# A change to a kernel

A Trainium2 kernel in raw Bass. Each change is traced through the code before it is run; then its result is given, and at the end why.

## The inputs

From the reference program:

~~~python
D_MODEL = 1024
BATCH = 1
SEQ = 512
DEPTH = 1
SSM_CH = 16
D_SSM = 512
SSM_GROUPS = D_SSM // SSM_CH
SSM_STATE = 64
N_HEADS = 8
HEAD_DIM = 64
D_ATTN = N_HEADS * HEAD_DIM
D_MIX = D_SSM + D_ATTN
IDX_HEADS = 8
IDX_DIM = 64
TOPK_MAX = 256
Q_BLOCK = 128
D_FF = 2816
CONV_W = 3
ROPE_THETA = 10000.0
EPS = 1e-6
D_IN_PROJ = D_SSM + 3 * D_ATTN + IDX_HEADS * IDX_DIM + IDX_DIM + IDX_HEADS
kernel_name = "hymba_s5_dsa_convffn_adaln"
~~~

The reference program's inputs, by name, type and shape:

~~~text
x: float32 [1, 512, 1024]
c: float32 [1, 1024]
positions: int32 [1, 512]
w_ada: float32 [1, 1024, 6144]
b_ada: float32 [1, 6144]
norm_mix: float32 [1, 1024]
w_in: float32 [1, 1024, 2632]
ssm_log_dt: float32 [1, 32]
ssm_a_re: float32 [1, 32, 64]
ssm_a_im: float32 [1, 32, 64]
ssm_b_re: float32 [1, 32, 64, 16]
ssm_b_im: float32 [1, 32, 64, 16]
ssm_c_re: float32 [1, 32, 16, 64]
ssm_c_im: float32 [1, 32, 16, 64]
ssm_d: float32 [1, 512]
ssm_w_glu: float32 [1, 512, 512]
ssm_b_glu: float32 [1, 512]
q_norm: float32 [1, 64]
k_norm: float32 [1, 64]
out_norm_ssm: float32 [1, 512]
out_norm_attn: float32 [1, 512]
w_out: float32 [1, 1024, 1024]
norm_ffn: float32 [1, 1024]
w_up: float32 [1, 1024, 5632]
conv_w: float32 [1, 3, 5632]
conv_b: float32 [1, 5632]
w_down: float32 [1, 2816, 1024]
~~~

## The kernel

This version passes the check below. Parts that the changes do not touch are left out, as marked.

~~~python
import math
from contextlib import ExitStack
import numpy as np
import concourse.bass as bass
from concourse import mybir
F32 = mybir.dt.float32
F32R = mybir.dt.float32r
I32 = mybir.dt.int32
ALU = mybir.AluOpType
ACT = mybir.ActivationFunctionType
AX = mybir.AxisListType.X
P = 128
SEQ, D_MODEL = 512, 1024
# ... lines 14 to 22 left out
TOPK = min(256, SEQ // 4)
D_FF, CONV_W = 2816, 3
FT = D_FF // P
UPS = FT // 2
EPS = 1e-6
ARENA = 30120
UNIT = 2048
TAIL = HD + HEADS
ATT_SCALE = 1.0 / math.sqrt(HD)
WI_SCALE = HEADS ** -0.5 * HD ** -0.5
MAGIC = 12582912.0
RSQRT_GUESS = 1597463007.0
TAKEN = -3.4028234663852886e38
FUTURE = -3.0e38
MASK = -1.0e30
def parts(x, bits, n):
    out = []
    for _ in range(n - 1):
        e = math.frexp(x)[1] - bits
        out.append(math.ldexp(float(round(math.ldexp(x, -e))), e))
        x -= out[-1]
    return out + [float(np.float32(x))]
TWO_PI = parts(2 * math.pi, 8, 4)
LN2 = parts(math.log(2.0), 12, 2)
U_QI, U_K, U_Q, U_U, U_V, U_GLU, U_OUT = 0, 2, 4, 6, 8, 10, 11
U_UP = U_OUT + 4
U_DOWN = U_UP + 2 * UPS
UNITS = U_DOWN + FT // 2
ADA_DVE = (8, 6)
X_BANKS = (6, 7, 4)
COLS = {U_U: 0, U_Q: 512, U_K: 1024, U_V: 1536, U_QI: 2048}
ATT_UNITS = TT * HEADS
S5_AT = {0: ("values", 2, 0), 1: ("values", 3, 0), 2: ("V", 0, 0), 3: ("V", 0, 1), 4: ("V", 1, 0), 5: ("V", 1, 1),
         6: ("u", 0, 0), 7: ("lags", 0, 0), 10: ("lags", 1, 0), 11: ("states", 0, 0), 12: ("u", 1, 0), 13: ("states", 1, 0),
         14: ("y", 0, 0), 15: ("y", 1, 0), 18: ("g", 0, 0), 20: ("g", 1, 0),
         21: ("glu", 0, 0), 22: ("glu", 1, 0), 23: ("glu", 2, 0), 24: ("glu", 3, 0)}
LAST_Y = 15
S5_LAST_G = 21
GELU_AT = {17: 0, 20: 1}
ADA_STEPS = {21: 1, 22: 1, 23: 1, 24: 3, 25: 2, 26: 2, 27: 2}
GATE2_AT = {1: (0, 1, 2), 2: (0,), 3: (0, 1, 2), 4: (0,)}
GATE2_SUM = 8
SQUARE_AT = {20: (0,), 22: (1,), 24: (4,), 25: (5,), 26: (6,), 27: (7,), 28: (2,)}
ROUNDS = {**{i: 2 for i in range(8)}, **{i: 4 for i in range(8, 12)}, 16: 3, 17: 3, 18: 2, 19: 1, 20: 2, 21: 2, 22: 2, 23: 1}
def top_k_rounds(i):
    t = i // HEADS + 1
    return ((t,),) * ROUNDS.get(i, 0), ((t,) if i < 24 and i % HEADS == 7 else ())
KEEP_BUSY = (*range(8, 24, 2), 28, 30)
OUT_BANK = ((4, 6, 7, 5), (0, 1, 2, 3))
LOGITS = 3
LO_DVE = U_GLU
def layer(nc, x, c, positions, w_ada, b_ada, norm_mix, w_in, ssm_log_dt, ssm_a_re, ssm_a_im, ssm_b_re,
          ssm_b_im, ssm_c_re, ssm_c_im, ssm_d, ssm_w_glu, ssm_b_glu, q_norm, k_norm, out_norm_ssm,
          out_norm_attn, w_out, norm_ffn, w_up, conv_w, conv_b, w_down, inv_freq, out):
    u_dram = nc.dram_tensor("u_dram", (SEQ, 512), F32, kind="Internal").ap()
    y_dram = nc.dram_tensor("y_dram", (SEQ, 512), F32, kind="Internal").ap()
    lag_dram = nc.dram_tensor("lag_dram", (CH, GROUPS, 2 * CHUNK - 1, CH), F32, kind="Internal").ap()
    with ExitStack() as ctx:
        def sb(name, shape, dt=F32, stack=ctx):
            return stack.enter_context(nc.sbuf_tensor(name, shape, dt))
        def sem(name):
            return ctx.enter_context(nc.semaphore(name))
        bank = [ctx.enter_context(nc.psum_tensor(f"bank{i}", [P, 512], F32)) for i in range(8)]
        xh = sb("xh", [P, TT, D_MODEL])
        w_raw = sb("w_raw", [P, 2, UNIT])
        w_hi = sb("w_hi", [P, 2, UNIT], F32R)
        w_lo = sb("w_lo", [P, 2, UNIT], F32R)
        ident = sb("ident", [P, P])
        ones = sb("ones", [P, P])
        vec_cols = sb("vec_cols", [P, 296])
        c_col = sb("c_col", [P, 3, KD])
        mod_cols = sb("mod_cols", [P, 6, KD])
        mod_pre = sb("mod_pre", [P, 2, KD])
        silu_c = c_col[:, 1, :]
        scale1, shift1, gate1, shift2, scale2, gate2 = (mod_cols[:, i, :] for i in range(6))
        wi = sb("wi", [P, TT, HEADS])
        stat = sb("stat", [P, 640])
        up32 = sb("up32", [P, 2, 512])
        act_in = ExitStack()
        act_hi = sb("act_hi", [P, KD, SEQ], F32R, act_in)
        act_lo = sb("act_lo", [P, KD, SEQ], F32R, act_in)
        act_in.close()
        s5_mem = sb("s5_mem", [P, 8192])
        mixer = ExitStack()
        arena = sb("arena", [P, ARENA], stack=mixer)
        def cut(a, *shape):
            n = math.prod(shape)
            assert a + n <= ARENA
            v = arena[:, a:a + n]
            names = "abcd"[:len(shape)]
            if len(shape) == 1:
                return v
            return v.rearrange(f"p ({' '.join(names)}) -> p {' '.join(names)}",
                               **{k: s for k, s in zip(names, shape)})
        KEYS = [P * (t + 1) for t in range(TT)]
# ... lines 118 to 140 left out
        gate1_row, gate2_row = cut(13056, D_MODEL), cut(26024, D_MODEL)
# ... lines 142 to 164 left out
        c_rows = xh[:, 0:2, :].rearrange("p t n -> p (t n)")[:, 0:1024].rearrange(
# ... lines 166 to 170 left out
        chunk_rows = xh[0:NCH, :, :].rearrange("c a n -> c (a n)")
        chunk_in = chunk_rows.rearrange("c (i n) -> c i n", i=CHUNK)
        group_in = xh[NCH:2 * NCH, :, :].rearrange("c a n -> c (a n)").rearrange("c (g m) -> c g m", g=GROUPS)
        hn = cut(16384, TT, D_MODEL)
# ... lines 175 to 202 left out
        ss_h, rstd_h = stat[:, 384:392], stat[:, 424:428]
# ... lines 204 to 211 left out
        S = {n: sem(n) for n in (
# ... lines 213 to 216 left out
            "x_t_read", "act_in_ready", "raw_loaded0", "raw_loaded1", "hi_ready", "lo_ready", "weights_used",
# ... lines 218 to 222 left out
            "gate2_ready", "bb_ready", "index_hi_ready", "rstd_h_ready", "mod2_ready", "hn_t", "hn_even",
# ... lines 224 to 228 left out
            "mix_t_read", "mix_in", "out_mm", "h_ready", "ss_h_ready", "hn_ready", "mlp_in", "up_mm",
# ... lines 230 to 232 left out
            "gate1_sum", "gate1_read", "bb_zero", "x_zero", "s5_bb_ready", "v_mm", "gate1_row", "gate2_row",
        )}
        def slot(n):
            return (n + 1) % 2
        def unit_view(buf, n, *shape):
            k, m = shape
            return buf[:, slot(n), 0:k * m].rearrange("p (k m) -> p k m", k=k)
# ... lines 240 to 270 left out
        def _(sp):
            def load(dst, src, s):
                sp.dma_start(dst, src).then_inc(S[s], 16)
            def unit(n, dst, src):
                if n >= 2:
                    sp.wait_ge(S["lo_ready"], n - 1)
                sp.dma_start(dst, src).then_inc(S[f"raw_loaded{slot(n)}"], 16)
            load(c_col[:, 0, :], c.rearrange("a (p k) -> p (a k)", p=P), "c_loaded")
            for t in range(TT):
                load(xh[:, t, :], x[0, t * P:(t + 1) * P, :], "x_loaded")
# ... lines 281 to 345 left out
            load(gate1_row, b_ada[0, 2048:3072].partition_broadcast(P), "gate1_row")
# ... lines 347 to 349 left out
            for t in range(TT):
                load(xh[:, t, :], x[0, t * P:(t + 1) * P, :], "x_again")
# ... lines 352 to 360 left out
            def up_units(j):
                for kh in range(2):
                    sp.wait_ge(S["lo_ready"], j * 2 + (U_UP + kh - 1))
                    for s in range(2):
                        sp.dma_start(w_raw[:, slot(U_UP + kh), :].rearrange("p (k s n) -> p k s n", k=4, s=2)[:, :, s, :],
                                     w_up_k[:, 4 * kh:4 * kh + 4, s, bass.ds(j * 256, 256)]
                                     ).then_inc(S[f"raw_loaded{slot(U_UP + kh)}"], 16)
# ... lines 368 to 374 left out
            with sp.Fori(0, FT // 2 - 1, 2) as j:
                for i in range(2):
                    sp.wait_ge(S["lo_ready"], j + (U_DOWN + i - 1))
                    for k in range(2):
                        sp.dma_start(w_raw[:, slot(U_DOWN + i), 1024 * k:1024 * k + 1024],
                                     w_down[0][bass.ds(j * 256 + (256 * i + P * k), P), :]
                                     ).then_inc(S[f"raw_loaded{slot(U_DOWN + i)}"], 16)
            sp.wait_ge(S["lo_ready"], UNITS - 2)
            for k in range(2):
                sp.dma_start(w_raw[:, slot(UNITS - 1), 1024 * k:1024 * k + 1024],
                             w_down[0, (FT - 2 + k) * P:(FT - 1 + k) * P, :]
                             ).then_inc(S[f"raw_loaded{slot(UNITS - 1)}"], 16)
            out_rows = out[0].rearrange("(t p) n -> p t n", p=P)
            for t in range(TT):
                for nb in range(2):
                    sp.wait_ge(S["sum_ready"], 2 * t + nb + 1)
                    sp.dma_start(out_rows[:, t, 512 * nb:512 * nb + 512], xh[:, t, 512 * nb:512 * nb + 512]
                                 ).then_inc(S["stored"], 16)
            sp.wait_ge(S["stored"], 16 * 2 * TT)
        def raw_count(n):
            total = 0
            for i in range(n % 2, n + 1, 2):
                total += 2 if i >= U_UP else 1
            return 16 * total
        @block.gpsimd
        def _(pool):
# ... lines 401 to 406 left out
            def lo(slot, width=UNIT):
                nc.gpsimd.tensor_tensor(w_lo[:, slot, 0:width], w_raw[:, slot, 0:width],
                                        w_hi[:, slot, 0:width].bitcast(F32), ALU.subtract).then_inc(S["lo_ready"], 1)
            nc.gpsimd.memset(s5_mem[:, 0:2048], 0.0).then_inc(S["zero_ready"], 1)
            link(nc.gpsimd.memset(ident[:], 0.0))
            nc.gpsimd.affine_select(out=ident[:], in_=ident[:], compare_op=ALU.not_equal, fill=1.0, base=0,
# ... lines 413 to 513 left out
                G.tensor_tensor(s5_bb[:, 1], s5_b[:, 0], by_channel(cf_i), ALU.mult)
                link(G.tensor_tensor(bb_part[1], s5_b[:, 1], by_channel(cf_r), ALU.mult))
                G.tensor_tensor(s5_bb[:, 0], s5_bb[:, 0], bb_part[0], ALU.subtract)
                G.tensor_tensor(s5_bb[:, 1], s5_bb[:, 1], bb_part[1], ALU.add).then_inc(S["s5_bb_ready"], 1)
                square(ur, ui, cos_t, sin_t)
                square(w3, w4, ur, ui)
                square(ur, ui, w3, w4)
                link(G.tensor_tensor(r8, mag, mag, ALU.mult))
                link(G.tensor_tensor(r8, r8, r8, ALU.mult))
                G.tensor_tensor(power_neg, power[:, 1, 1:, :], power[:, 1, 1:, :], ALU.subtract)
                link(G.tensor_tensor(r8, r8, r8, ALU.mult))
                G.tensor_tensor(power_neg, power_neg, power[:, 1, 1:, :], ALU.subtract).then_inc(S["s5_params"], 1)
            def s5_diagonals():
                mask = s5_p[0:2 * CH, 2]
                pool.wait_ge(S["d_loaded"], 32)
                pool.wait_ge(S["s5_bb_ready"], 1)
                link(G.tensor_tensor(mask, ident[0:2 * CH, 0:CH], ident[0:2 * CH, CH:2 * CH], ALU.add))
                for q in range(2):
                    hp = slice(64 * q, 64 * q + 64)
                    link(G.tensor_copy(bb_diag[hp, :, :, CH * q:CH * q + CH], s5_bb[hp]))
                G.tensor_tensor(d_eye, d_eye, mask.unsqueeze(1).broadcast_to([2 * CH, GP, CH]), ALU.mult
                                ).then_inc(S["bb_ready"], 1)
                pool.wait_ge(S["bb_ready"], 1)
            s5_rest()
            for n in (1, 2, 4, 8):
                turn_step(n)
            s5_diagonals()
            future(1)
            turn_step(16)
            future(2)
            turn_step(32)
            future(3)
            pool.wait_ge(S["turn_ready"], 1)
            pool.wait_ge(S["vt_ready"], 1)
            for part in range(3):
                source_of_v(G, link, 1, part)
            pool.wait_ge(S["rot_ready"], 9)
            pool.wait_ge(S["turned_ready"], 13)
            pool.wait_ge(S["vt_ready"], 2)
            weigh_lags(0)
            weigh_lags(1)
            pool.wait_ge(S["scanned"], 1)
            turned_states(G, link, 0)
            pool.wait_ge(S["s5_state1"], 1)
            pool.wait_ge(S["lo_ready"], U_GLU)
# ... lines 559 to 567 stand in the diff
                    lo(slot(U_UP + i))
            pool.wait_ge(S["hi_ready"], UNITS)
            lo(slot(UNITS - 1))
        @block.scalar
        def _(act):
            chain = [0]
            def link(ins):
                chain[0] += 1
                ins.then_inc(S["act_chain"], 1)
                act.wait_ge(S["act_chain"], chain[0])
            def hi(n, width=UNIT):
                act.wait_ge(S[f"raw_loaded{slot(n)}"], raw_count(n))
                if n >= 2:
                    act.wait_ge(S["weights_used"], n - 1)
                nc.scalar.activation(w_hi[:, slot(n), 0:width], w_raw[:, slot(n), 0:width], ACT.Copy
                                     ).then_inc(S["hi_ready"], 1)
            def load(dst, src, s):
                act.dma_start(dst, src).then_inc(S[s], 16)
            rows = lambda v, n: v.rearrange("(a p) -> a p", a=n)
            load(vec_rows[0:GP, 3, :], ssm_a_re[0].rearrange("(g q) p -> g (q p)", q=2), "rows_loaded")
            load(vec_rows[GP:2 * GP, 3, :], ssm_a_im[0].rearrange("(g q) p -> g (q p)", q=2), "rows_loaded")
            load(dt_rows[32:32 + GP, :], ssm_log_dt[0].rearrange("(g q) -> g q", q=2), "rows_loaded")
            load(vec_rows[0:48, 0, :], rows(b_ada[0], 48), "rows_loaded")
            load(vec_rows[48:56, 0, :], rows(norm_mix[0], KD), "rows_loaded")
            load(vec_rows[56:64, 0, :], rows(norm_ffn[0], KD), "rows_loaded")
            load(vec_rows[64:68, 0, :], rows(out_norm_ssm[0], 4), "rows_loaded")
            load(vec_rows[68:72, 0, :], rows(out_norm_attn[0], 4), "rows_loaded")
            load(vec_rows[0:88, 1, :], conv_w[0, 0:2, :].rearrange("j (a p) -> (j a) p", p=P), "rows_loaded")
            load(vec_rows[0:44, 2, :], rows(conv_w[0, 2, :], 44), "rows_loaded")
            load(vec_rows[44:88, 2, :], rows(conv_b[0], 44), "rows_loaded")
            act.wait_ge(S["c_loaded"], 16)
            nc.scalar.activation(c_col[:, 2, :], c_col[:, 0, :], ACT.Tanh, scale=0.5).then_inc(S["tanh_c"], 1)
            act.wait_ge(S["x_loaded"], 16 * TT)
            for t in range(TT):
                if t >= 2:
                    act.wait_ge(S["ss_x_ready"], t - 1)
                nc.scalar.activation(square_at[t % 2], xh[:, t, :], ACT.Square,
                                     accum_out=ss_x[:, t:t + 1]).then_inc(S["ss_x_ready"], 1)
            act.wait_ge(S["vec_t"], 1)
            nc.scalar.activation(vec_cols[:], bank[4][:, 0:296], ACT.Copy).then_inc(S["vec_cols_ready"], 1)
            act.wait_ge(S["rstd_x_ready"], 1)
            for t in range(TT):
                nc.scalar.activation(xh[:, t, :], xh[:, t, :], ACT.Copy, scale=rstd_x[:, t:t + 1]
                                     ).then_inc(S["xn_ready"], 1)
# ... lines 612 to 616 left out
            hi(U_QI)
            act.wait_ge(S["zeros_stored"], 32)
            for k in range(KD):
                if k == 4:
                    hi(U_QI + 1)
# ... lines 622 to 662 left out
            hi(U_K)
            for t in range(TT):
                result(0, t, pre, *(("proj_ready", t + 1) if t < TT - 1 else ("weights_used", U_QI + 2)))
            hi(U_K + 1)
# ... lines 667 to 680 left out
            for t in range(TT):
# ... lines 682 to 685 left out
                if t == 2:
                    hi(U_Q)
# ... lines 688 to 699 left out
            hi(U_Q + 1)
# ... lines 701 to 708 left out
            hi(U_U)
# ... lines 710 to 716 left out
            hi(U_U + 1)
# ... lines 718 to 724 left out
            hi(U_V)
            for t in range(TT):
                if t < TT - 1:
                    result(3, t, v_tok, "proj_ready", 3 * 3 + t + 1)
                else:
                    result(3, t, v_tok, "weights_used", U_U + 2)
                    hi(U_V + 1)
# ... lines 732 to 826 left out
            for i in range(ATT_UNITS):
# ... lines 828 to 832 left out
                    probs(i + 1)
                if i in GELU_AT:
                    half = GELU_AT[i]
                    ns = slice(256 * half, 256 * half + 256)
                    act.wait_ge(S[f"y_loaded{half}"], 16)
                    nc.scalar.activation(y_ssm[:, :, ns], y_ssm[:, :, ns], ACT.Gelu_apprx_tanh).then_inc(S["gelu_ready"], 1)
                if i in S5_AT:
                    s5(*S5_AT[i])
                if i == 3:
                    hi(U_GLU)
                if i == 5:
                    hi(U_OUT)
                for n in SQUARE_AT.get(i, ()):
                    square_y(n)
            turned_probs(ATT_UNITS - 1)
            for k in range(2):
                mix_hi(k, 6 + k % 2)
            square_y(3)
            for k in (2, 3):
                mix_hi(k, 6 + k % 2)
            hi(U_OUT + 1)
            for k in range(4, KD):
                mix_hi(k, 2 + k % 2)
            def square_h(nb, t):
                n = 4 * nb + t
                act.wait_ge(S["h_ready"], n + 1)
                if n >= 2:
                    act.wait_ge(S["ss_h_ready"], n - 1)
                nc.scalar.activation(h_square_to[n % 2], xh[:, t, 512 * nb:512 * nb + 512], ACT.Square,
                                     accum_out=ss_h[:, n:n + 1]).then_inc(S["ss_h_ready"], 1)
            def scale_h(t):
                act.wait_ge(S["rstd_h_ready"], 1 if t == 1 else 2)
                nc.scalar.activation(hn[:, t, :], xh[:, t, :], ACT.Copy, scale=rstd_h[:, t:t + 1]).then_inc(S["hn_ready"], 1)
            def modulate(k, src, cols, nth, ready):
                if nth >= 2:
                    act.wait_ge(S["mlp_in"], nth - 1)
                for dst in (up32[:, k % 2, cols], act_hi[:, k, cols]):
                    ins = nc.scalar.activation(dst, src, ACT.Identity, scale=scale2[:, k:k + 1], bias=shift2[:, k:k + 1])
                ins.then_inc(S[ready], 1)
            hi(U_OUT + 2)
            for t in range(TT):
                square_h(0, t)
            hi(U_OUT + 3)
            hi(U_UP)
# ... lines 877 to 891 stand in the diff
                modulate(k, bank[4 + k // 4][:, k % 4 * P:(k % 4 + 1) * P], slice(3 * P, SEQ), KD + k, "hn_read")
            act.wait_ge(S["mlp_in"], 2 * KD)
            def hi_ahead(j, kh):
                act.wait_ge(S[f"raw_loaded{kh}"], j * 32 + (raw_count(U_UP + kh) + 32))
                act.wait_ge(S["weights_used"], j * 2 + (U_UP + kh + 1))
                nc.scalar.activation(w_hi[:, kh, :], w_raw[:, kh, :], ACT.Copy).then_inc(S["hi_ready"], 1)
            with act.Fori(0, UPS) as j:
                hi_ahead(j, 0)
                for q in range(4):
                    f = (0, 1, FT, FT + 1)[q]
                    if q < 3:
                        act.wait_ge(S["up_mm"], j * 3 + (q + 1))
                    else:
                        act.wait_ge(S["weights_used"], j * 2 + (U_UP + 2))
                    nc.scalar.activation(conv[:, q, :], bank[q][:], ACT.Identity,
                                         scale=vec_cols[:, bass.ds(j * 2 + (C_W2 + f), 1)],
                                         bias=vec_cols[:, bass.ds(j * 2 + (C_CB + f), 1)]
                                         ).then_inc(S["tap_ready"], 1)
                hi_ahead(j, 1)
                for q in range(2):
                    act.wait_ge(S["conv_ready"], j * 4 + (q + 1))
                    nc.scalar.activation(conv[:, q, :], conv[:, q, :], ACT.Gelu_apprx_tanh
                                         ).then_inc(S["gelu_up"], 1)
                for q in range(2):
                    act.wait_ge(S["ff32_ready"], j * 2 + (q + 1))
                    nc.scalar.activation(ff_hi[:, bass.ds(j * 2 + q, 1), :].rearrange("p a t -> p (a t)"),
                                         up32[:, q, :], ACT.Copy).then_inc(S["ff_hi_ready"], 1)
            for n in range(U_DOWN + 2, UNITS):
                hi(n)
        @block.vector
        def _(dve):
            V = nc.vector
            count = {}
            def link(ins, s="dve_chain"):
                count[s] = count.get(s, 0) + 1
                ins.then_inc(S[s], 1)
                dve.wait_ge(S[s], count[s])
            def marked(ins):
                signal(ins, "dve_chain")
                return count["dve_chain"]
            def signal(ins, s):
                count[s] = count.get(s, 0) + 1
                ins.then_inc(S[s], 1)
            def rsqrt(y, v, t, s="dve_chain"):
# ... lines 936 to 940 left out
                    link(V.scalar_tensor_tensor(y, t, 1.5, y, ALU.add, ALU.mult), s if n == 2 else "dve_chain")
# ... lines 942 to 986 left out
            def lo(n):
                dve.wait_ge(S["hi_ready"], n + 1)
                V.tensor_tensor(w_lo[:, slot(n), :], w_raw[:, slot(n), :], w_hi[:, slot(n), :].bitcast(F32), ALU.subtract
                                ).then_inc(S["lo_ready"], 1)
# ... lines 991 to 1016 left out
            lo(U_QI)
            first_mod(0)
            def split(k, s, ready):
                n = k
                dve.wait_ge(S[s], n + 1)
                signal(V.tensor_tensor(act_lo[:, k, :], up32[:, n % 2, :], act_hi[:, k, :].bitcast(F32), ALU.subtract),
# ... lines 1023 to 1029 left out
            for k in range(KD):
# ... lines 1031 to 1033 left out
                elif k == 3:
                    lo(U_QI + 1)
# ... lines 1036 to 1048 left out
            signal(V.tensor_tensor(tail_lo[:], tail_raw, tail_hi[:].bitcast(F32), ALU.subtract), "tail_lo")
            exp(mag, w2, kk, k1, w1)
            lo(U_K)
# ... lines 1052 to 1073 left out
            def query_lo(t):
                ts = slice(t * P, (t + 1) * P)
                dve.wait_ge(S["index_hi_ready"], t + 1)
                signal(V.tensor_tensor(qi_lo[:, :, ts], bank[4 + t % 2][:].rearrange("p (g t) -> p g t", g=4),
                                       qi_hi[:, :, ts].bitcast(F32), ALU.subtract), "turned_read")
            for t in range(TT):
                dve.wait_ge(S["proj_read"], t + 1)
                rotate(pre[:, t, :], rot[:, t, :], 0, t, HEADS, "rot_ready")
                if t == 1:
                    lo(U_K + 1)
# ... lines 1084 to 1094 left out
            signal(V.tensor_copy(ki_rot.rearrange("p (t a d) -> p t a d", t=TT, a=2)[:, :, 1, :],
# ... lines 1096 to 1098 left out
            lo(U_Q)
            query_lo(3)
            dve.wait_ge(S["index_hi_ready"], 5)
            signal(V.tensor_tensor(ki_lo[:], bank[4][:], ki_hi[:].bitcast(F32), ALU.subtract), "turned_read")
# ... lines 1103 to 1137 left out
            lo(U_Q + 1)
# ... lines 1139 to 1142 left out
            lo(U_U)
# ... lines 1144 to 1146 left out
            lo(U_U + 1)
# ... lines 1148 to 1153 left out
            lo(U_V)
            norm_rotate(1, 2)
            norm_rotate(1, 3)
            lo(U_V + 1)
# ... lines 1158 to 1161 left out
            def logits(i):
# ... lines 1163 to 1166 left out
                signal(V.tensor_tensor_reduce(out=logit[:, i % LOGITS, 0:KEYS[t]], in0=bank[i % 2][:, 0:KEYS[t]], in1=bias[t],
                                              scale=q_scale[:, i:i + 1], scalar=3.0e38, op0=ALU.add, op1=ALU.min,
                                              accum_out=neg_max[:, i:i + 1]), "logit_ready")
            def heads_out(t):
# ... lines 1171 to 1173 left out
                signal(V.tensor_tensor(y_attn[:, t, :].rearrange("p (h d) -> p h d", h=HEADS),
                                       bank[4 + t % 2][:].rearrange("p (h d) -> p h d", h=HEADS),
                                       rinv[:, w].unsqueeze(2).broadcast_to([P, HEADS, HD]), ALU.mult), "y_attn_ready")
            def add_d(half):
                for i in range(2):
                    dve.wait_ge(S["lags_ready"], 2 * half + i + 1)
                    g = 4 * i
                    signal(V.tensor_tensor(lags[half][:, g:g + 4, 0, :], lags[half][:, g:g + 4, 0, :],
# ... lines 1182 to 1207 left out
            def g_lo(k):
                dve.wait_ge(S["g_t_read"], k + 1)
                signal(V.tensor_tensor(act_lo[:, k, :], bank[6 + k % 2][:], act_hi[:, k, :].bitcast(F32), ALU.subtract),
                       "glu_in")
            def gated(t):
                dve.wait_ge(S["tanh_z"], t + 1)
                signal(V.scalar_tensor_tensor(y_ssm[:, t, :], up32[:, t % 2, :], 1.0, y_ssm[:, t, :], ALU.add, ALU.mult),
                       "glu_read")
            def mix_lo(k, b):
                dve.wait_ge(S["mix_t_read"], k + 1)
                signal(V.scalar_tensor_tensor(act_lo[:, k, :], bank[b][:], vec_cols[:, C_NSSM + k:C_NSSM + k + 1],
                                              act_hi[:, k, :].bitcast(F32), ALU.mult, ALU.subtract), "mix_in")
            def norm_y(w, y, scale):
# ... lines 1221 to 1225 left out
                for t in range(TT):
                    signal(V.tensor_scalar(y[:, t, :], y[:, t, :], rstd_y[:, 4 * w + t:4 * w + t + 1], None, ALU.mult),
# ... lines 1228 to 1249 left out
                        elif stage == "glu" and back == 2:
                            gated(half)
                    for _ in range(ADA_STEPS.get(j, 0)):
                        late_ada(ada_at[0] // 4, (ada_at[0] % 4,))
                        ada_at[0] += 1
            dve.wait_ge(S["ss_y_ready"], 7)
            norm_y(0, y_ssm, 0.5)
            heads_out(TT - 1)
            for k in range(4):
                mix_lo(k, 6 + k % 2)
            dve.wait_ge(S["ss_y_ready"], 8)
            norm_y(1, y_attn, 1)
            dve.wait_ge(S["lo_ready"], U_OUT + 1)
            lo(U_OUT + 1)
            for k in range(4, KD):
                mix_lo(k, 2 + k % 2)
            dve.wait_ge(S["gate1_sum"], 1)
            dve.wait_ge(S["gate1_row"], 16)
            for nb in range(2):
                ns = slice(512 * nb, 512 * nb + 512)
                link(V.tensor_tensor(gate1_row[:, ns], bank[nb][:], gate1_row[:, ns], ALU.add), "gate1_read")
            late_ada(3)
            lo(U_OUT + 2)
            late_ada(4)
            dve.wait_ge(S["x_again"], 16 * TT)
            def residual(src, gate, t, nb, ready):
                ns = slice(512 * nb, 512 * nb + 512)
                link(V.tensor_tensor(up32[:, t % 2, :], src[:], gate[:, ns], ALU.mult))
                signal(V.tensor_tensor(xh[:, t, ns], up32[:, t % 2, :], xh[:, t, ns], ALU.add), ready)
            def mixed(nb, t):
                dve.wait_ge(*((S["out_mm"], 3 * nb + t + 1) if t < TT - 1 else (S["weights_used"], U_OUT + 2 * nb + 2)))
                if t >= 2:
                    dve.wait_ge(S["h_ready"], 4 * nb + t - 1)
                residual(bank[OUT_BANK[nb][t]], gate1_row, t, nb, "h_ready")
            def rstd_of_h(tiles):
                n = len(tiles)
                ts = slice(tiles[0], tiles[-1] + 1)
                dve.wait_ge(S["ss_h_ready"], 4 + tiles[-1] + 1)
                link(V.tensor_tensor(ss_h[:, ts], ss_h[:, ts], ss_h[:, 4 + tiles[0]:4 + tiles[-1] + 1], ALU.add))
                link(V.tensor_scalar(ss_h[:, ts], ss_h[:, ts], 1 / D_MODEL, EPS, ALU.mult, ALU.add))
                rsqrt(rstd_h[:, ts], ss_h[:, ts], work[:, 64:64 + n], "rstd_h_ready")
            for t in range(TT):
                mixed(0, t)
            lo(U_OUT + 3)
            late_ada(5)
# ... lines 1295 to 1310 stand in the diff
                                       ALU.subtract), "mlp_in")
# ... lines 1312 to 1317 stand in the diff
            gate2_at = [0]
            def convolved(j, steps):
                for q in range(4):
                    f = (0, 1, FT, FT + 1)[q]
                    dve.wait_ge(S["tap_ready"], j * 4 + (q + 1))
                    V.scalar_tensor_tensor(conv[:, q, 1:], bank[q][:, 0:SEQ - 1],
                                           vec_cols[:, bass.ds(j * 2 + (C_W1 + f), 1)], conv[:, q, 1:],
                                           ALU.mult, ALU.add).then_inc(S["conv_read"], 1)
                    dve.wait_ge(S["conv_read"], j * 4 + (q + 1))
                    V.scalar_tensor_tensor(conv[:, q, 2:], bank[q][:, 0:SEQ - 2],
                                           vec_cols[:, bass.ds(j * 2 + (C_W0 + f), 1)], conv[:, q, 2:],
                                           ALU.mult, ALU.add).then_inc(S["conv_ready"], 1)
                    if q in steps:
                        late_ada(6 + gate2_at[0] // 4, (gate2_at[0] % 4,))
                        gate2_at[0] += 1
                for q in range(2):
                    dve.wait_ge(S["gelu_up"], j * 2 + (q + 1))
                    dve.wait_ge(S["conv_ready"], j * 4 + 4)
                    V.tensor_tensor(up32[:, q, :], conv[:, q, :], conv[:, 2 + q, :], ALU.mult
                                    ).then_inc(S["ff32_ready"], 1)
                for q in range(2):
                    dve.wait_ge(S["ff_hi_ready"], j * 2 + (q + 1))
                    V.tensor_tensor(ff_lo[:, bass.ds(j * 2 + q, 1), :].rearrange("p a t -> p (a t)"), up32[:, q, :],
                                    ff_hi[:, bass.ds(j * 2 + q, 1), :].rearrange("p a t -> p (a t)").bitcast(F32),
                                    ALU.subtract).then_inc(S["ff_lo_ready"], 1)
            for j in range(GATE2_SUM):
                convolved(j, GATE2_AT.get(j, ()))
            dve.wait_ge(S["ada_sum_ready"], 2)
            dve.wait_ge(S["gate2_row"], 16)
            for nb in range(2):
                ns = slice(512 * nb, 512 * nb + 512)
                link(V.tensor_tensor(gate2_row[:, ns], bank[6 + nb][:], gate2_row[:, ns], ALU.add), "gate2_ready")
            with dve.Fori(GATE2_SUM, UPS) as j:
                convolved(j, ())
            for t in range(TT):
                for nb in range(2):
                    n = 2 * t + nb
                    dve.wait_ge(S["down_mm"], n + 1)
                    if n >= 2:
                        dve.wait_ge(S["sum_ready"], n - 1)
                    ns = slice(512 * nb, 512 * nb + 512)
                    link(V.tensor_tensor(up32[:, nb, :], bank[n][:], gate2_row[:, ns], ALU.mult))
                    signal(V.tensor_tensor(xh[:, t, ns], up32[:, nb, :], xh[:, t, ns], ALU.add), "sum_ready")
        @block.tensor
        def _(pe):
            T = nc.tensor
            def mm3(dst, lhs_hi, lhs_lo, rhs_hi, rhs_lo, start, stop):
                T.matmul(dst, lhs_hi, rhs_hi, start=start, stop=False)
                T.matmul(dst, lhs_hi, rhs_lo, start=False, stop=False)
                return T.matmul(dst, lhs_lo, rhs_hi, start=False, stop=stop)
            def flip(dst, src, n=P, at=0):
                return T.matmul(dst, src, ident[at:at + n, at:at + n], is_transpose=True, start=True, stop=True)
            def over_partitions(dst, acc):
                for i in range(4):
                    ins = T.matmul(dst[:, i:i + 1], acc[:, i * P:(i + 1) * P], ones[:, 0:1], start=True, stop=True)
# ... lines 1373 to 1382 left out
            def ada_direct(v):
                pe.wait_ge(S["ada_first_loaded3"], 32)
                for nb in range(4):
                    at = 2 * KD + 4 * v + nb
                    for k in range(ADA_DVE[1], KD):
                        T.matmul(bank[5][:, at:at + 1], ada_first[:, 1, k, v, nb * P:(nb + 1) * P], silu_c[:, k:k + 1],
# ... lines 1389 to 1394 left out
            def warm(n):
                T.matmul(bank[3][:, 0:n], ident[:], xh[:, 0, 0:n], start=True, stop=True)
            def turn_x(k):
# ... lines 1398 to 1401 left out
                for t in range(TT):
                    ins = flip(bank[X_BANKS[k % 3]][:, t * P:(t + 1) * P], xh[:, t, k * P:(k + 1) * P])
# ... lines 1404 to 1413 left out
            def first_project():
                wh, wl = ([unit_view(w, U_QI + kh, 4, 512) for kh in range(2)] for w in (w_hi, w_lo))
                for k in range(KD):
                    if k % 4 == 0:
                        pe.wait_ge(S["lo_ready"], U_QI + k // 4 + 1)
# ... lines 1419 to 1446 left out
            def project(n0, nth, banks=0, out_sem="proj_ready", free=None, between={}):
                for kh in range(2):
                    n = n0 + kh
                    pe.wait_ge(S["lo_ready"], n + 1)
# ... lines 1451 to 1491 left out
            def score_pair(pair):
# ... lines 1493 to 1501 left out
                T.matmul(a, qi_hi[up, g, ts], ki_hi[up, ks], start=True, stop=False)
                T.matmul(b, qi_hi[down, g, ts], ki_hi[down, ks], start=True, stop=False)
                T.matmul(a, qi_hi[up, g, ts], ki_lo[up, ks], start=False, stop=False)
                T.matmul(b, qi_hi[down, g, ts], ki_lo[down, ks], start=False, stop=False)
                T.matmul(a, qi_lo[up, g, ts], ki_hi[up, ks], start=False, stop=True).then_inc(S["score_mm"], 1)
                T.matmul(b, qi_lo[down, g, ts], ki_hi[down, ks], start=False, stop=True).then_inc(S["score_mm"], 1)
# ... lines 1508 to 1528 left out
            pe.wait_ge(S["lo_ready"], U_V + 1)
# ... lines 1530 to 1533 left out
            pe.wait_ge(S["lo_ready"], U_V + 2)
# ... lines 1535 to 1538 left out
            def logits(i):
# ... lines 1540 to 1543 left out
                T.matmul(bank[i % 2][:, 0:KEYS[t]], q_t[hp, h // 2, t * P:(t + 1) * P], k_t[hp, h // 2, 0:KEYS[t]],
# ... lines 1545 to 1553 left out
            def values(i):
# ... lines 1555 to 1560 left out
                for s in range(t + 1):
                    ins = T.matmul(bank[4 + t % 2][:, h * HD:(h + 1) * HD], prob_t[:, i % 2, s * P:(s + 1) * P],
                                   v_tok[:, s, h * HD:(h + 1) * HD], start=(s == 0), stop=(s == t))
                ins.then_inc(S["pv_done"], 1)
            def s5(stage, half, part):
# ... lines 1566 to 1574 left out
                if stage == "glu":
                    t = half
                    if t == 0:
                        pe.wait_ge(S["lo_ready"], U_GLU + 1)
# ... lines 1579 to 1584 left out
                    T.matmul(bank[6 + t % 2][:], ones[0:1, :], b_glu_row, start=True, stop=False)
# ... lines 1586 to 1627 left out
                elif stage == "states":
# ... lines 1629 to 1631 left out
                    for g in range(NG):
                        hp = slice(64 * (g % 2), 64 * (g % 2) + 64)
                        for r in range(2):
                            ins = T.matmul(bank[6 + r][hp, (g // 2) * NCH:(g // 2 + 1) * NCH],
                                           s5_v[half][:, g // 2, r, hp], s5_u[half][:, g, :], start=True, stop=True)
                    ins.then_inc(S["state_mm"], 1)
                elif stage == "lags":
# ... lines 1639 to 1641 left out
                    for g in range(GH):
                        for r in range(2):
                            ins = T.matmul(bank[6 + g // 4][0:2 * CH, (g % 4) * P:(g % 4 + 1) * P],
# ... lines 1645 to 1649 left out
                else:
# ... lines 1651 to 1657 left out
                    for g in range(GH):
                        o = bank[6 + g // 4][:, (g % 4) * P:(g % 4 + 1) * P]
                        for q in range(2):
                            T.matmul(o[NCH * q:NCH * (q + 1)], s5_u[half][:, 2 * g + q, :], s5_m[half][:, 2 * g + q, :],
                                     start=True, stop=False)
                        for r in range(2):
                            for q in range(2):
                                hp = slice(64 * q, 64 * q + 64)
                                ins = T.matmul(o[hp], s5_x[half][hp, r, g, :],
# ... lines 1667 to 1677 left out
            def keep_busy(i):
                T.matmul(bank[2 + i % 2][:], ident[:], k_t[:, 0, :], start=True, stop=True)
            for i in range(0, ATT_UNITS + 4, 2):
                if i < ATT_UNITS:
                    if i in KEEP_BUSY:
# ... lines 1683 to 1697 left out
            for nb in range(2):
                ins = T.matmul(bank[nb][:], ones[:], ada_late_acc[0][:, 512 * nb:512 * nb + 512], start=True, stop=True)
# ... lines 1700 to 1711 left out
                    ins = mm3(bank[OUT_BANK[nb][t]][:], act_hi[:, k, ts], act_lo[:, k, ts], wh[:, i, :], wl[:, i, :],
                              k == 0, k == KD - 1)
                if t == TT - 1:
                    ins.then_inc(S["weights_used"], 1)
                elif kh:
                    ins.then_inc(S["out_mm"], 1)
            pe.wait_ge(S["y_attn_ready"], 3)
            pe.wait_ge(S["lo_ready"], U_OUT + 1)
            out_product(0, 0)
            out_product(0, 1)
            pe.wait_ge(S["yn_ready"], 8)
            mix(4, 2)
            mix(5, 3)
            out_product(0, 2)
            for k in (6, 7):
                pe.wait_ge(S["mix_in"], k - 1)
                mix(k, 2 + k % 2)
            out_product(0, 3)
            for n in (1, 2, 3):
                pe.wait_ge(S["lo_ready"], U_OUT + n + 1)
                if n == 2:
                    pe.wait_ge(S["gate1_read"], 2)
                for t in range(TT):
                    if n >= 2 and t == TT - 1:
                        pe.wait_ge(S["ada_used"], 2 * n)
                        pe.wait_ge(S["h_ready"], 1)
                        for i in (2 * n - 4, 2 * n - 3):
                            ins = over_partitions(bank[4][:, 4 * i:4 * i + 4],
                                                  ada_late_acc[1 + i // 2][:, 512 * (i % 2):512 * (i % 2) + 512])
                        if n == 3:
                            ins.then_inc(S["ada_sum_ready"], 1)
                    out_product(n, t)
            def turn_hn(k):
                if k >= 3:
                    pe.wait_ge(S["hn_read"], k - 2)
                for t in range(3):
                    ins = flip(bank[5 + k % 3][:, t * P:(t + 1) * P], hn[:, t, k * P:(k + 1) * P])
                ins.then_inc(S["hn_t"], 1)
            def turn_last_hn(half):
                for k in range(4 * half, 4 * half + 4):
                    ins = flip(bank[4 + half][:, k % 4 * P:(k % 4 + 1) * P], hn[:, 3, k * P:(k + 1) * P])
                ins.then_inc(S["hn_last_t"], 1)
            def up_first():
                early, last = slice(0, 3 * P), slice(3 * P, SEQ)
# ... lines 1756 to 1766 stand in the diff
                    for q in range(4):
# ... lines 1768 to 1774 stand in the diff
                        pe.wait_ge(S["hn_read"], 7)
                        turn_last_hn(1)
                for k in range(KD):
                    pe.wait_ge(S["mlp_in"], KD + k + 1)
                    for q in range(4):
                        ins = product(q, k, last)
                        if k == KD - 1 and q < 3:
                            ins.then_inc(S["up_mm"], 1)
                    if k % 4 == 3:
                        ins.then_inc(S["weights_used"], 1)
            def up(j):
                for kh in range(2):
                    pe.wait_ge(S["lo_ready"], j * 2 + (U_UP + kh + 1))
                    wh, wl = unit_view(w_hi, U_UP + kh, 4, 512), unit_view(w_lo, U_UP + kh, 4, 512)
                    for q in range(4):
                        qs = slice(q * P, (q + 1) * P)
                        if kh == 0:
                            pe.wait_ge(S["conv_ready"], j * 4 + (q - 3))
                        for i in range(4):
                            k = 4 * kh + i
                            ins = mm3(bank[q][:], wh[:, i, qs], wl[:, i, qs], act_hi[:, k, :], act_lo[:, k, :],
                                      k == 0, k == KD - 1)
                        if q == 3:
                            ins.then_inc(S["weights_used"], 1)
                        elif kh == 1:
                            ins.then_inc(S["up_mm"], 1)
            up_first()
            with pe.Fori(1, GATE2_SUM) as j:
                up(j)
            pe.wait_ge(S["ada_used"], 8)
            for i in range(2):
                ins = T.matmul(bank[6 + i][:], ones[:], ada_late_acc[3][:, 512 * i:512 * i + 512], start=True, stop=True)
            ins.then_inc(S["ada_sum_ready"], 1)
            with pe.Fori(GATE2_SUM, UPS) as j:
                up(j)
            def down_weights(slot):
                return (w[:, slot, :].rearrange("p (k n) -> p k n", k=2) for w in (w_hi, w_lo))
            def down(slot, k0, first):
                wh, wl = down_weights(slot)
                for i in range(2):
                    for t in (2, 3, 0, 1) if first else range(TT):
                        ts = slice(t * P, (t + 1) * P)
                        fh, fl = ff_hi[:, k0 + i, ts], ff_lo[:, k0 + i, ts]
                        if first and i == 0 and t == 3:
# ... lines 1819 to 1826 left out
            pe.wait_ge(S["lo_ready"], U_DOWN + 1)
            down(slot(U_DOWN), 0, True)
            for n in range(1, FT // 2 - 1):
                pe.wait_ge(S["ff_lo_ready"], 2 * n + 2)
                pe.wait_ge(S["lo_ready"], U_DOWN + n + 1)
                down(slot(U_DOWN + n), 2 * n, False)
            pe.wait_ge(S["ff_lo_ready"], FT)
            pe.wait_ge(S["lo_ready"], UNITS)
            for t in range(TT):
                ts = slice(t * P, (t + 1) * P)
                for nb in range(2):
                    ns = slice(512 * nb, 512 * nb + 512)
                    for k in (FT - 2, FT - 1):
                        wh, wl = down_weights(slot(UNITS - 1))
# ... lines 1841 to 1861 left out
~~~

## The check

Each version is built for the chip and then run in the instruction-level simulator with its race detector on. The run must end, and the outputs must be finite and agree with the reference within bounds. A version can fail by a data race, a semaphore race, a deadlock, NaN or inf, wrong values, a read of memory that it has not written, or a refusal by the build. The simulator fills memory that was never written with NaN and refuses most reads of bytes that still belong to an earlier tile. The race detector takes semaphore waits and drains, with what follows from them, as order. Queue order serves between TensorE's matmuls and transposes, except in the row-tile case below; on another engine it does not order a compute instruction's write after an earlier compute instruction's read, whatever the distance. It also counts as data races, when nothing orders them, two engines on one PSUM bank and 32-partition quadrant, reads included; two matmuls from different row tiles of one tiling mode into one bank and quadrant; and two Pool instructions in which different Q7 cores both read or both write the same 16 partitions, the cores being counted from each operand's start partition. A wait on an engine's compute instruction covers its earlier compute instructions. Most reads of SBUF or PSUM bytes last written under another tensor's name are refused, padding included.

## Change 1, to the kernel above

~~~diff
--- before.py
+++ after.py
@@ -559,9 +559,7 @@
             for n in (U_GLU, U_OUT):
                 pool.wait_ge(S["hi_ready"], n + 1)
                 lo(slot(n))
-            pool.wait_ge(S["lo_ready"], U_UP + 1)
-            pool.wait_ge(S["hi_ready"], U_UP + 2)
-            lo(slot(U_UP + 1))
+            pool.wait_ge(S["lo_ready"], U_UP + 2)
             with pool.Fori(2, 2 * UPS + 10, 2) as j:
                 for i in range(2):
                     pool.wait_ge(S["hi_ready"], j + (U_UP + i + 1))
@@ -877,15 +875,17 @@
             for t in range(3):
                 square_h(1, t)
             scale_h(1)
-            square_h(1, 3)
             act.wait_ge(S["mod2_ready"], 1)
             act.wait_ge(S["weights_used"], U_OUT + 4)
             for k in range(KD):
                 act.wait_ge(S["hn_t"], k + 1)
                 modulate(k, bank[5 + k % 3][:, 0:3 * P], slice(0, 3 * P), k, "hn_read")
+                if k == 0:
+                    act.wait_ge(S["h_ready"], 8)
                 if k == 1:
                     hi(U_UP + 1)
-                if k == 2:
+                    square_h(1, 3)
+                if k == 3:
                     scale_h(3)
             for k in range(KD):
                 act.wait_ge(S["hn_last_t"], k // 4 + 1)
@@ -1295,16 +1295,16 @@
             lo(U_UP)
             for t in range(3):
                 mixed(1, t)
-            rstd_of_h((0, 1, 2))
-            for t in (0, 2):
-                signal(V.tensor_scalar(hn[:, t, :], xh[:, t, :], rstd_h[:, t:t + 1], None, ALU.mult), "hn_even")
-            mixed(1, 3)
             dve.wait_ge(S["ada_sum_ready"], 1)
             sums = bank[4][:, 0:2 * KD].rearrange("p (v k) -> p v k", v=2)
             b = vec_cols[:, C_BADA + 3 * KD:C_BADA + 5 * KD].rearrange("p (v k) -> p v k", v=2)
             link(V.tensor_tensor(mod_cols[:, 3:5, :], sums, b, ALU.add))
             link(V.scalar_tensor_tensor(scale2, scale2, 1.0, vec_cols[:, C_NFFN:C_NFFN + KD], ALU.add, ALU.mult),
                  "mod2_ready")
+            rstd_of_h((0, 1, 2))
+            for t in (0, 2):
+                signal(V.tensor_scalar(hn[:, t, :], xh[:, t, :], rstd_h[:, t:t + 1], None, ALU.mult), "hn_even")
+            mixed(1, 3)
             def hn_lo(k, cols, nth):
                 dve.wait_ge(S["hn_read"], nth + 1)
                 signal(V.tensor_tensor(act_lo[:, k, cols], up32[:, k % 2, cols], act_hi[:, k, cols].bitcast(F32),
@@ -1312,6 +1312,8 @@
             for k in range(KD):
                 hn_lo(k, slice(0, 3 * P), k)
                 if k == 1:
+                    lo(U_UP + 1)
+                if k == 2:
                     rstd_of_h((3,))
             for k in range(KD):
                 hn_lo(k, slice(3 * P, SEQ), KD + k)
@@ -1756,11 +1758,14 @@
                 def product(q, k, cols):
                     wh, wl = (unit_view(w, U_UP + k // 4, 4, 512)[:, k % 4, q * P:(q + 1) * P] for w in (w_hi, w_lo))
                     return mm3(bank[q][:, cols], wh, wl, act_hi[:, k, cols], act_lo[:, k, cols], k == 0, k == KD - 1)
+                pe.wait_ge(S["h_ready"], 4)
+                T.matmul(bank[7][:], ident[:], gate1_row[:, 0:512], start=True, stop=True)
                 pe.wait_ge(S["hn_even"], 2)
                 pe.wait_ge(S["hn_ready"], 1)
                 for k in range(3):
                     turn_hn(k)
                 pe.wait_ge(S["h_ready"], 8)
+                T.matmul(bank[3][:], ident[:], gate1_row[:, 0:512], start=True, stop=True)
                 for k in range(KD):
                     pe.wait_ge(S["lo_ready"], U_UP + k // 4 + 1)
                     pe.wait_ge(S["mlp_in"], k + 1)
@@ -1768,7 +1773,7 @@
                         product(q, k, early)
                     if k + 3 < KD:
                         turn_hn(k + 3)
-                    if k == 4:
+                    if k == 5:
                         pe.wait_ge(S["hn_ready"], 2)
                         turn_last_hn(0)
                     if k == 6:
~~~

### Trace

1. The hunks in order.
- Pool: drops `lo(slot(U_UP + 1))` and its two waits; now waits `lo_ready` at U_UP + 2. Touches w_lo slot 1.
- Scalar: `square_h(1, 3)` moves into the k loop after `hi(U_UP + 1)`; a wait on `h_ready` 8 follows modulate 0; `scale_h(3)` moves from k == 2 to k == 3. Touches up32, ss_h, hn.
- Vector: the mod2 block (bank 4, mod_cols 3 and 4) moves ahead of `rstd_of_h((0, 1, 2))`, the even hn tiles and `mixed(1, 3)`.
- Vector: `lo(U_UP + 1)` is added after `hn_lo(1)`; `rstd_of_h((3,))` moves to after `hn_lo(2)`.
- Tensor: two filler matmuls of ident by gate1_row, into banks 7 and 3, behind `h_ready` 4 and 8.
- Tensor: `turn_last_hn(0)` moves from k == 4 to k == 5.

2. Constants: U_OUT = 11, U_UP = 15, UPS = 11, U_DOWN = 37, UNITS = 48. Unit 15 sits in slot 0, unit 16 in slot 1.

3. Does `lo_ready` still count right? Vector's `lo(U_UP)` makes 16 and `lo(U_UP + 1)` makes 17. Pool waits for 17, then its loop starts with j = 2, i = 0: `hi_ready` 18, and its increment makes 18. A middle trip, j = 16, covers units 31 and 32; the last, j = 30, covers 45 and 46; the tail covers 47. The total is 48. Increments 16 and 17 come from one engine, and Pool's 18 follows a wait that only Vector's 17 can meet, so no two engines compete for a value.

4. Is w_lo slot 1 free when Vector writes unit 16? Its last reader was unit 14 in `out_product(3, t)`. Vector waits only `hi_ready` 17, but that increment follows Scalar's `act.wait_ge(S["weights_used"], n - 1)` with n = 16, that is 15, the end of unit 14. The same `hi` waits `raw_loaded1`, so the raw bytes have landed. Pool's removed waits on `hi_ready` 17 and `lo_ready` 16 are both implied by 17. Pool's later write of slot 1 (unit 18) follows `hi_ready` 19, which follows `weights_used` 17, so unit 16's matmuls, themselves behind `lo_ready` 17, are over.

5. Vector's new order: `lo(U_UP)`, `mixed(1, 0..2)`, then the wait on `ada_sum_ready` 1. Could Tensor be waiting for something later on Vector? Tensor raises it at n = 3, t = 3 after `ada_used` 6 and `h_ready` 1; `late_ada(5)` stands before `lo(U_UP)`, and h_ready 1 came in the first half. Nothing from `mixed(1, 3)` is needed, so the wait is met. The body of late_ada is left out; its place ahead of the wait is unchanged.

6. Is bank 4 safe during the earlier read of `sums`? After ada_sum_ready Tensor writes bank 3 (`OUT_BANK[1][3]`), then banks 7, 5, 6, 7 and 3, 0 to 2. Its next bank 4 write is `turn_last_hn(0)`, behind `hn_ready` 2, hence behind Scalar's `mod2_ready` wait. No overlap results.

7. up32. `mixed(1, 3)` uses half 1 (t % 2), `mixed(1, 2)` half 0. Modulate 0 writes half 0 and may now run before `h_ready` 8. Is that enough? `square_h(1, 2)` earlier waited n + 1 = 7, which is `mixed(1, 2)`. Modulate 1 writes half 1, and the new `act.wait_ge(S["h_ready"], 8)` precedes it. Modulate 2 waits mlp_in 1, modulate 3 mlp_in 2. Each rewrite has its line.

8. act_hi and act_lo: modulate 0 follows `weights_used` 15, so the out products have finished reading; `hn_lo(0)` follows hn_read 1 and inherits that.

9. Circular wait in the k loop? Run by hand. Tensor turns k = 0, 1, 2 after hn_even 2 and hn_ready 1, then waits h_ready 8. Vector: rstd needs ss_h_ready 7, which Scalar gives before `scale_h(1)`; then hn_even, then `mixed(1, 3)` behind weights_used 15. Scalar: modulate 0, h_ready 8, modulate 1, hi(16), `square_h(1, 3)` (ss_h_ready at least 6 is met), giving 8. Vector: hn_lo 0, hn_lo 1, lo(16).
 Scalar's modulate 2 needs mlp_in 1; then hn_lo 2; then `rstd_of_h((3,))`, which needs ss_h_ready 8, already given. Scalar's modulate 3 needs hn_t 4: Tensor at k = 0 has lo_ready 16, mlp_in 1 and hn_read 1, so it turns k = 3. `scale_h(3)` needs rstd_h_ready 2, which Vector reaches after hn_lo 2 without needing modulate 3. The chain goes forward.

10. Tensor at k = 4 needs lo_ready 17 (step 3) and mlp_in 5. At k = 5 hn_ready 2 comes from `scale_h(3)`, behind modulate 3 only. At k = 6 hn_read 7 needs hn_t 7, turned at Tensor's k = 3. The last modulates use hn_last_t 1 and 2, raised at k = 5 and 6. Bank 5 is rewritten only after hn_read 7, which is modulate 6, its last reader.

11. Fillers. Bank 7 was `OUT_BANK[0][2]`, read by `mixed(0, 2)`, h_ready 3; the wait is 4. Bank 3 was read by `mixed(1, 3)`, h_ready 8, and the wait is 8. Both matmuls are fp32, 512 columns, one 2 KiB bank, which the Trainium skill allows in its PSUM rules. gate1_row got its final sum before `gate1_read` 2, on which Tensor has waited, and `mixed(1, 3)` needs it up to h_ready 8.
 Could it be overwritten before the second filler? In the printed code no arena write there precedes up_mm: hn starts at 16384 and gate1_row ends at 14080, and the conv and ff writes follow up_mm, after the filler in Tensor order. Some load lines are left out.

12. Does stale filler data remain? Bank 7 is rewritten by `turn_hn(2)` in columns 0:384, all that Scalar reads. Bank 3 gets a start matmul at k == 0 in both column ranges, and the skill says that one clears the bits over the bank; the early group is finished before the last group starts. All 512 columns are replaced.

13. `square_h(1, 3)` writes h_square_to[1], whose place is left out. Its bytes were already written by n = 5, and its wait on ss_h_ready covers that use. Its input xh[:, 3, 512:1024] is covered by h_ready 8. `scale_h(3)` reads the same rows later. ss_h column 7 is not among columns 0:3 and 4:7 of the first rstd, and rstd_h column 3 is apart from 0 to 2.

14. Weighing: no printed line yields an unordered access, an unmeetable wait or a competing increment. The riskiest new access is modulate 1's write of up32 half 1 now that `square_h(1, 3)` no longer comes first; the added `act.wait_ge(S["h_ready"], 8)` closes it. Remaining doubt lies in the unseen places of h_square_to and the late loads. The forecast is that the version will pass.

Verdict before the run: it passes the check (chance of passing: 88 in 100).

### Result

The version passed the check. It also gave the right result on a Trainium2 chip.

## Why change 1 passed

A near version failed with a data race:

~~~text
RaceCondition: Single-core race (core 0)
WRITE(up32) without proper synchronization with prior op READ(up32) which is DVE instruction #576, but this WRITE is only synchronized with DVE instructions through #574.
Prior Instruction I-2585 : DVE TensorTensor wait:S[dve_chain]>=325 out=[dt.float32@xh_set+3584:[[4096, 128], [1, 512]]] in=[dt.float32@up32_set+512:[[1024, 128], [1, 512]], dt.float32@xh_set+3584:[[4096, 128], [1, 512]]] op=AluOpType.add  update:S[h_ready]++1
[cut]
~~~

From that version to this one:

~~~diff
--- before.py
+++ after.py
@@ -68,5 +68,5 @@
     t = i // HEADS + 1
     return ((t,),) * ROUNDS.get(i, 0), ((t,) if i < 24 and i % HEADS == 7 else ())
-KEEP_BUSY = range(8, 24, 2)
+KEEP_BUSY = (*range(8, 24, 2), 28, 30)
 OUT_BANK = ((4, 6, 7, 5), (0, 1, 2, 3))
 LOGITS = 3
@@ -882,6 +882,7 @@
                 modulate(k, bank[5 + k % 3][:, 0:3 * P], slice(0, 3 * P), k, "hn_read")
                 if k == 0:
+                    act.wait_ge(S["h_ready"], 8)
+                if k == 1:
                     hi(U_UP + 1)
-                if k == 1:
                     square_h(1, 3)
                 if k == 3:
~~~

The weak point is `up32` half 1. `mixed(1, 3)` on Vector stores its product there and its final add reads it back, raising `h_ready` to 8. `modulate(1)` on Scalar writes the same half, and has no `mlp_in` wait because `nth` is below 2. In the kernel before the change, `square_h(1, 3)` stood ahead of the loop, so its `act.wait_ge(S["h_ready"], n + 1)`, with n = 7, ordered the two. The change moves `square_h(1, 3)` behind modulate 1 and puts `act.wait_ge(S["h_ready"], 8)` after modulate 0 instead.

The near version lacked that wait: `hi(U_UP + 1)` followed modulate 0, and `square_h(1, 3)` came only after modulate 1. Its message names the prior read exactly: `xh_set+3584` is 3·1024 + 512, and `up32_set+512` is half 1, so #576 is the add of `mixed(1, 3)`. The writer is not named; it is likely modulate 1. Order "through #574" likely comes from `hn_even` 2 by way of `hn_t`, just before the multiply and the add.

Modulate 0 needs only `h_ready` 7, which `square_h(1, 2)` gave. The rule, that a write on one engine must wait for another engine's earlier read, comes from the message and from the skill's account of engines ordered only by semaphores.

The trace in hindsight. Step 7 decided it, and step 14 named the same access and line as the riskiest. Two statements in step 10 are false. "behind modulate 3 only": `scale_h(3)` also waits `rstd_h_ready` 2, as step 9 says. "Bank 5 is rewritten only after hn_read 7": that holds for `turn_last_hn(1)`, while `turn_hn(3)` rewrites bank 5 after `hn_read` 1 and `turn_hn(6)` after 4. Neither alters the conclusion. Steps 11 and 13 rested partly on left-out lines, the places of `h_square_to`, `conv` and the late loads. The simulator pass settles those doubts for the checker; on the chip the result was right.

To carry over. When an instruction that carried a semaphore wait is moved later on its engine, check each instruction it used to precede for buffers that wait protected, and find the line that now orders each one.
